# A change to a kernel

A Trainium2 kernel in Tile for eight cores. Each change is traced through the code before it is run; then its result is given, and at the end why.

## The inputs

From the reference program:

~~~python
D_MODEL = 2048
BATCH = 1
SEQ = 512
DEPTH = 1
MEM_LEN = 256
HEAD_DIM = 64
A_WIDTH = 3 * D_MODEL // 8
A_HEADS = A_WIDTH // HEAD_DIM
A_PATTERNS = ((128, 1), (512, 4), (2048, 16))
B_WIDTH = D_MODEL // 4
B_HEADS = B_WIDTH // HEAD_DIM
BLOCK_Q = 128
C_HEADS = 4
C_VW = 3 * D_MODEL // 8
C_DV = C_VW // C_HEADS
C_DK = C_DV // 2
C_KW = C_HEADS * C_DK
C_GATE_RANK = 16
C_GATE_TAU = 16.0
C_CHUNK = 64
MIX_WIDTH = A_WIDTH + B_WIDTH + C_VW
PROJ_SPLITS = (A_WIDTH, A_WIDTH, A_WIDTH, B_WIDTH, B_WIDTH, B_WIDTH, B_HEADS, C_KW, C_KW, C_VW, C_VW, C_GATE_RANK)
PROJ_WIDTH = sum(PROJ_SPLITS)
CROSS_HEADS = 4
CROSS_DH = 128
CROSS_WIDTH = CROSS_HEADS * CROSS_DH
D_FF = ((8 * D_MODEL // 3 + 127) // 128) * 128
CONV_W = 3
REL_BUCKETS = 32
REL_MAX_DIST = 2048
EPS = 1e-6
kernel_name = 'hybrid_dilated_fox_gla_block'
_drawn_inputs = setup_float32
def setup_float32(seed: int = 0) -> dict:
    key = jax.random.key(0)
    ks = jax.random.split(key, 21)
    def nrm(k, shape, scale):
        return jax.random.normal(k, shape, jnp.float32) * scale
    def gain(k, shape):
        return 1.0 + 0.05 * jax.random.normal(k, shape, jnp.float32)
    return {
        'x': nrm(ks[0], (BATCH, SEQ, D_MODEL), 1.0),
        'mem': nrm(ks[1], (BATCH, MEM_LEN, D_MODEL), 1.0),
        'rel_table': nrm(ks[2], (REL_BUCKETS, A_HEADS), 0.5),
        'mem_norm': gain(ks[3], (D_MODEL,)),
        'norm_final': gain(ks[4], (D_MODEL,)),
        'norm_mix': gain(ks[5], (DEPTH, D_MODEL)),
        'w_in': nrm(ks[6], (DEPTH, D_MODEL, PROJ_WIDTH), D_MODEL ** -0.5),
        'f_bias': 3.0 + nrm(ks[7], (DEPTH, B_HEADS), 0.1),
        'c_gate_w2': nrm(ks[8], (DEPTH, C_GATE_RANK, C_KW), C_GATE_RANK ** -0.5),
        'c_gate_b': nrm(ks[9], (DEPTH, C_KW), 0.1),
        'c_norm': gain(ks[10], (DEPTH, C_DV)),
        'w_out': nrm(ks[11], (DEPTH, MIX_WIDTH, D_MODEL), MIX_WIDTH ** -0.5),
        'norm_cross': gain(ks[12], (DEPTH, D_MODEL)),
        'w_cq': nrm(ks[13], (DEPTH, D_MODEL, CROSS_WIDTH), D_MODEL ** -0.5),
        'w_ckv': nrm(ks[14], (DEPTH, D_MODEL, 2 * CROSS_WIDTH), D_MODEL ** -0.5),
        'w_co': nrm(ks[15], (DEPTH, CROSS_WIDTH, D_MODEL), CROSS_WIDTH ** -0.5),
        'norm_ffn': gain(ks[16], (DEPTH, D_MODEL)),
        'w_up': nrm(ks[17], (DEPTH, D_MODEL, 2 * D_FF), D_MODEL ** -0.5),
        'conv_w': nrm(ks[18], (DEPTH, CONV_W, D_FF), CONV_W ** -0.5),
        'conv_b': nrm(ks[19], (DEPTH, D_FF), 0.02),
        'w_down': nrm(ks[20], (DEPTH, D_FF, D_MODEL), D_FF ** -0.5),
    }
def setup_float32(seed=0):
    import zlib
    import numpy as np
    out = dict(_drawn_inputs(seed))
    spreads = {}
    factors = {'mem_norm': 7.73,
     'f_bias': 54.48,
     'c_gate_b': 3.45,
     'c_norm': 2.95,
     'norm_cross': 8.0,
     'conv_b': 36.901,
     'norm_ffn': 8.0}
    for name, (base, spread) in spreads.items():
        noise = np.random.default_rng([zlib.crc32(name.encode()), seed]).standard_normal(out[name].shape)
        drawn = base * np.exp(spread * noise) if base else spread * noise
        out[name] = __import__('jax').numpy.asarray(drawn.astype(out[name].dtype))
    for name, factor in factors.items():
        out[name] = (out[name] * factor).astype(out[name].dtype)
    return out
def setup_inputs():
    return {k: jnp.asarray(v).astype(jnp.bfloat16) for k, v in setup_float32(0).items()}
~~~

## The kernel

This version passes the check below. Parts that the changes do not touch are left out, as marked.

~~~python
import math
import numpy as np
import ml_dtypes
import concourse.bass as bass
from concourse import mybir
G = 2
S, D, KT = 512, 2048, 16
R = S // G
NB = R // 128
NCH = R // 64
RO = R // 8
EPS = 1e-6
# ... lines 13 to 16 left out
BF = mybir.dt.bfloat16
HF = mybir.dt.float16
F32 = mybir.dt.float32
# ... lines 20 to 30 left out
def _bucket(dist):
    d = np.maximum(dist, 1).astype(np.float32)
    large = 16 + (np.log(d / 16) / math.log(2048 / 16) * 16).astype(np.int32)
    return np.where(dist < 16, dist, np.minimum(large, 31)).astype(np.int32)
def _bias_tables():
    t = np.zeros((3, 34, 640), np.float32)
    t[:, 32] = NEG
    for n, top in enumerate((511, 383, 511)):
        for u in range(639):
            d = top - u
            if 0 <= d < S:
                c = int(d <= 128) + int(d % 4 == 0) + int(d % 16 == 0)
                if c:
                    t[n, _bucket(np.array([d]))[0], u] = 1.0
                    hi = np.float32(ml_dtypes.bfloat16(math.log(c)))
# ... lines 46 to 48 left out
class Plan:
    HOP = 0.12
    def __init__(self):
        self.free = {}
        self.flags = {}
        self.slots = {}
        self.ready = 0.0
        self.last = None
        self.queue = []
        self.dma = 0.0
        self.bias = 0.0
    def issue(self, engine, cost, latency=0.0):
        start = max(self.free.get(engine, 0.0), self.ready + (self.HOP if self.last != engine else 0.0))
# ... lines 62 to 69 stand in the diff
            self.dma = max(self.dma, at) + cost
            if f:
                self.flags[f] = self.dma + 2.0
            if f and f == flag:
                break
    def eta(self, flag):
        if flag in self.flags:
            return self.flags[flag]
        t = self.dma
        for at, cost, f in self.queue:
            t = max(t, at) + cost
            if f == flag:
                return t + 2.0
        return None
    def send(self, cost):
        t = self.ready + 0.8
        self.drain(t + 1.0)
        self.dma = max(self.dma, t) + cost
        return self.dma + 1.5
    def add(self, flag, at=None):
        self.flags[flag] = self.ready if at is None else at
    def spawn(self, gen):
        self.threads.append([self.ready, self.last, gen, None, 0.0])
    def run(self, *gens):
        self.threads = threads = [[0.0, None, *(g if isinstance(g, tuple) else (0.0, g))] for g in gens]
        threads[:] = [[t, e, g, None, bias] for t, e, bias, g in threads]
        while threads:
            best = key = None
            for t in threads:
                blocked, at = t[3], t[0]
                if blocked is not None:
                    if isinstance(blocked, str):
                        if not self.slots[blocked]:
                            continue
                    else:
                        etas = [self.eta(f) for f in blocked]
                        if None in etas:
                            continue
                        at = max(at, *etas)
                now = self.free.get("PE", 0.0)
                k = ((max(at, now) if t[4] > 0 else at + t[4]), t[4]) if at <= now else (at, t[4])
                if best is None or k < key:
                    best, key = t, k
            assert best is not None, [t[3] for t in threads]
            if isinstance(best[3], tuple):
                for f in best[3]:
                    if f not in self.flags:
                        self.drain(0.0, f)
                best[0] = max([best[0]] + [self.flags[f] for f in best[3]])
            self.ready, self.last, best[3] = best[0], best[1], None
            try:
                r = next(best[2])
            except StopIteration:
                threads.remove(best)
                continue
            best[0], best[1] = self.ready, self.last
            if isinstance(r, float):
                best[0] = max(best[0], r)
            elif r is not None:
                best[3] = r
class Engine:
    def __init__(self, real, name, plan):
        self._real, self._name, self._plan = real, name, plan
    def __getattr__(self, op):
# ... lines 134 to 136 left out
        def call(*a, **k):
# ... lines 138 to 143 left out
            if self._name == "PE":
                cost = max(n * 0.52e-3 * (4 if op == "matmul" and k["rhs"].dtype == F32 else 1), 0.03)
            elif self._name == "ACT":
                cost, latency = 0.1 + n * 0.84e-3, 0.12
            elif self._name == "POOL":
                cost = 0.1 + n * 1.1e-3
            else:
                src = k.get("in_", k.get("in0", a[1] if len(a) > 1 else None))
                fast = op in ("tensor_copy", "tensor_scalar") and src.space != bass.MemoryType.PSUM
                cost = 0.07 + n * (0.55e-3 if fast else 1.04e-3)
            self._plan.issue(self._name, cost, latency)
# ... lines 155 to 159 left out
def _kernel(tc, ins, outs):
    nc = tc.nc
    F = Plan()
    pool, sync = nc.gpsimd, nc.sync
    pe, dve, act = Engine(nc.tensor, "PE", F), Engine(nc.vector, "DVE", F), Engine(nc.scalar, "ACT", F)
    gp = Engine(nc.gpsimd, "POOL", F)
# ... lines 166 to 171 stand in the diff
    causal_c = nc.inline_tensor(causal.astype(bf16), name="causal_c")
    triu_c = nc.inline_tensor(np.triu(np.ones((64, 64), np.float32)), name="triu_c")
    sel_np = np.zeros((4, 64, 8), np.float32)
    for m in range(4):
        sel_np[m, :, 2 * m:2 * m + 2] = 1.0
    sel_c = nc.inline_tensor(sel_np, name="sel_c")
# ... lines 178 to 181 left out
    const_guard, cp = enter("const", "left")
    wq_guard, wqp = enter("wq", "left")
    pb_guard, pb = enter("attn", "left")
    pa_guard, p1 = enter("proj", "right")
# ... lines 186 to 188 left out
    F.slots = {t: [0.0] * n for t, n in COUNT.items()}
# ... lines 190 to 192 left out
    def slot(tag, shape, dt, name):
# ... lines 194 to 197 left out
        if t > F.ready:
            F.ready = t
# ... lines 200 to 211 left out
    def give(tag):
        F.slots[tag].append(F.ready)
    def wait(*flags):
        if not all(f in F.flags for f in flags):
            yield flags
        F.ready = max([F.ready] + [F.flags[f] for f in flags])
    def until(t):
        if t > F.ready:
            yield float(t)
# ... lines 221 to 225 left out
    def enter_exchange(stream, outs, sems):
        aps = [t[:] for t in outs]
        with tc.collective(replica_groups=GROUPS, shared_outs=aps, sems=sems, stream=stream) as cc:
            cc.wait_entry_barrier(synchronizes=aps)
        return [cc, list(cc.sems)]
    ALL, EACH = dict(repeat="R p f -> S p R f"), dict(rearrange="R p S f -> S p R f")
    def send(block, cost, *parts):
        cc, slots = block
# ... lines 234 to 238 left out
        return F.send(cost)
    def gather(block, dst, src):
        return send(block, size(dst[:]) * 2 / 0.36e6, (dst, src[:], ALL))
# ... lines 242 to 245 left out
    def copy(e, out, in_, scale=None):
        if e is act:
            act.activation(out, in_, ACTF.Copy, scale=1.0 if scale is None else scale)
        elif scale is None:
            dve.tensor_copy(out, in_)
        else:
            dve.tensor_scalar(out=out, in0=in_, scalar1=scale, scalar2=None, op0=ALU.mult)
    wT = [p1.tile([128, KT, 128], BF, name=f"wT{i}") for i in range(3)]
    wT.append(p1.tile([128, KT, 112], BF, name="wT3"))
    wT.append(p1.tile([128, KT, 97], BF, name="wT4"))
    wRc = p1.tile([128, KT, 192], BF, name="wRc")
    O_QA, O_KA, O_VA, O_QB, O_KB, O_VB, O_F = 0, 768, 1536, 2304, 2816, 3328, 3840
    O_CQ, O_CK, O_CV, O_CR, O_GL = 3848, 4232, 4616, 5384, 6152
    ident = cp.tile([128, 128], HF, name="ident")
    identb = p1.tile([128, 128], BF, name="identb")
    grows = cp.tile([32, 128], BF, name="grows")
    gcols = cp.tile([128, 4, KT], BF, name="gcols")
    gains = {n: gcols[:, i, :] for i, n in enumerate(("norm_mix", "mem_norm", "norm_cross", "norm_ffn"))}
    side_t = wqp.tile([128, 2, D], BF, tag="w_co0", bufs=1, name="side")
# ... lines 265 to 267 left out
    pid = sync.partition_id()
    apid = act.partition_id()
    pair = pid // 2
    for b in range(4):
        e, i = ((sync, pid), (act, apid))[b % 2]
        e.dma_start(out=xo[16 * b:16 * b + 16, :], in_=ins["x"][0, bass.ds(i * 16 + b * 128, 16), :])
    sync.dma_start(out=side[64:96, :], in_=ins["mem"][0, bass.ds(pid * 32, 32), :])
    act.dma_start(out=identb[:], in_=identb_c[:, :])
    act.dma_start(out=gains["norm_mix"], in_=ins["norm_mix"][0].rearrange("(p k) -> p k", k=KT))
    act.preload_act_table_set(TABLE)
    act.dma_start(out=gains["mem_norm"], in_=ins["mem_norm"].rearrange("(p k) -> p k", k=KT))
    for i, n in enumerate(("norm_cross", "norm_ffn")):
# ... lines 280 to 293 stand in the diff
    col(wT[3], 96, 16, slice(O_GL, O_GL + 16), "w3")
    col(wT[4], 0, 96, bass.ds(pair * 96 + O_CK, 96))
    qA = pb.tile([64, S], HF, name="qA")
    kA = pb.tile([128, S], HF, name="kA")
    qH = pb.tile([128, G, R // 2], HF, name="qH")
# ... lines 299 to 301 left out
    Cc = [pb.tile([97, R + 1], F32, name=f"Cc{g}") for g in range(G)]
    states = pb.tile([96, G * NCH + 1, 96], F32, name="states")
    eAB = [pb.tile([128, 8, R], HF, name=f"eAB{g}") for g in range(G)]
    eC = [pb.tile([96, 8, R], HF, name=f"eC{g}") for g in range(G)]
# ... lines 306 to 312 stand in the diff
    a2a = [cp.tile([128, 8, 2 * RO], HF, name=f"a2a{g}") for g in range(G)]
    a_outs = [t[:] for t in (*xg, xm, kvT, *ssaC, *eC, *eAB, *eH, *a2a)]
    a_block = tc.collective(replica_groups=GROUPS, shared_outs=a_outs, sems=32, stream="a")
    acc = a_block.__enter__()
    xa = [acc, list(acc.sems)]
# ... lines 318 to 320 left out
    rel = cp.tile([34, 2], BF, name="rel")
    dve.memset(rel[:], 1.0)
    oh = [pb.tile([34, 640], BF, tag=t, bufs=1, name="oh") for t in ("sg", "osb")]
    fb_b = cp.tile([128, 1], BF, name="fb_b")
    cw2 = cp.tile([16, 96], BF, name="cw2")
    cgb_b = cp.tile([96, 1], BF, name="cgb_b")
    cn_bc = cp.tile([64, 96], BF, name="cn_bc")
    cmask = pb.tile([128, 512], BF, name="cmask")
    triu = cp.tile([64, 64], F32, name="triu")
    sel = cp.tile([64, 8], F32, name="sel")
    with nc.allow_non_contiguous_dma(reason="small vectors"):
        pool.dma_start(out=rel[0:32, 0:1], in_=ins["rel_table"][:, bass.ds(ppid, 1)])
        pool.dma_start(out=rel[0:32, 1:2], in_=ins["rel_table"][:, bass.ds(ppair + 8, 1)])
        pool.dma_start(out=oh[0][:], in_=onehot_c[0, :, :])
        pool.dma_start(out=oh[1][:], in_=onehot_c[bass.ds(phalf + 1, 1), :, :].rearrange("a p r -> (a p) r"))
        pool.dma_start(out=ident[:], in_=ident_c[:, :])
        pool.dma_start(out=cw2[:], in_=ins["c_gate_w2"][0, :, bass.ds(ppair * 96, 96)])
        pool.dma_start(out=cgb_b[:], in_=ins["c_gate_b"][0, bass.ds(ppair * 96, 96)].unsqueeze(1))
        pool.dma_start(out=fb_b[:], in_=ins["f_bias"][0:1, bass.ds(ppid, 1)].to_broadcast([128, 1]))
        pool.dma_start(out=triu[:], in_=triu_c[:, :])
        pool.dma_start(out=cmask[:], in_=causal_c[:, :])
        pool.dma_start(out=cn_bc[:], in_=ins["c_norm"][0:1, bass.ds(phalf * 96, 96)].to_broadcast([64, 96]))
        pool.dma_start(out=sel[:], in_=sel_c[bass.ds(ppair, 1), :, :].rearrange("a p r -> (a p) r"))
    acc.wait_entry_barrier(synchronizes=a_outs)
    a_block.__exit__(None, None, None)
    onesb = cp.tile([128, 128], BF, name="onesb")
    dve.memset(onesb[:], 1.0)
    eps_t = cp.tile([128, 1], F32, name="eps_t")
    dve.memset(eps_t[:], EPS)
    onesf = cp.tile([128, 128], F32, name="onesf")
    dve.memset(onesf[:], 1.0)
    fb = cp.tile([128, 1], F32, name="fb")
    cgb = cp.tile([96, 1], F32, name="cgb")
    toe = [pb.tile([128, 512], F32, name=f"toe{h}") for h in range(2)]
    pidv = dve.partition_id()
    halfv = pidv % 2
    halfa = apid % 2
    w_cq = wqp.tile([128, KT, 512], BF, name="w_cq")
# ... lines 359 to 366 stand in the diff
        col(wRc, 96, 96, bass.ds(pid * 96 + O_CR, 96), "wc", after)
        col(wT[2], 0, 64, bass.ds(pid * 64 + O_QB, 64))
        col(wT[2], 64, 64, bass.ds(pid * 64 + O_KB, 64), "w2")
        for t, o in ((0, O_QA), (1, O_KA)):
            col(wT[t], 0, 64, bass.ds(pid * 64 + o, 64))
            col(wT[t], 64, 64, bass.ds(pair * 64 + (o + 512), 64), f"w{t}")
        yield from wait("toe_out")
        wRa = W["a"] = p1.tile([128, KT, 192], BF, tag="wRa", bufs=1, name="wRa")
        col(wRa, 0, 64, bass.ds(pid * 64 + O_VA, 64))
        col(wRa, 64, 64, bass.ds(pair * 64 + (O_VA + 512), 64))
        col(wRa, 128, 64, bass.ds(pid * 64 + O_VB, 64), "wa")
        bulk_load(wck, ins["w_ckv"][0].rearrange("(p k) c -> p k c", k=KT), 1.56, "wck")
        wout = ins["w_out"][0]
        bulk_load(woH[:], wout[512:768, :].rearrange("(r p) c -> p r c", p=64), 0.4)
        t = pb.tile([128, 2, 8, 256], BF, name="wo")
        bulk_load(t[0:64, 0], wout[0:512, :].rearrange("(r p) c -> p r c", p=64), 0.8)
        bulk_load(t[64:128, 0], wout[768:1280, :].rearrange("(r p) c -> p r c", p=64), 0.8)
        bulk_load(t[0:96, 1], wout[1280:2048, :].rearrange("(r p) c -> p r c", p=96), 1.2, "wo")
        wo["AB"], wo["C"] = t[:, 0], t[0:96, 1]
        yield from wait("sss0")
        for k in range(0, KT, 4):
            if k == CQ:
# ... lines 389 to 394 stand in the diff
            sync.dma_start(out=cws[20 + i:21 + i, 64:112], in_=src[bass.ds(pid * FC + 640, 48)].unsqueeze(0))
    def inv_sqrt(out, ss, n):
        act.activation(out, ss, ACTF.Ln, bias=eps_t[0:out.shape[0], :], scale=1.0 / n)
# ... lines 398 to 400 left out
    xv = [t[:].rearrange("p r (k b f) -> p k b r f", b=NB, f=16) for t in xg]
    def blocks(g):
        yield from wait(f"x{g}")
        for k in range(0, KT, 4):
            for b in range(NB):
                o = xc[g][:, k:k + 4, b, :].rearrange("p k (r f) -> p k r f", f=16)
# ... lines 407 to 412 stand in the diff
        junk2 = pb.tile([96, D // 2], BF, tag="sbuf_s", bufs=3, name="junk2")
        ss = pb.tile([96, 4], F32, name="ss")
        act.activation(junk[:], side[:, 0:D // 2], ACTF.Square, accum_out=ss[:, 0:1])
        dve.tensor_tensor_reduce(out=junk2[:], in0=side[:, D // 2:D], in1=side[:, D // 2:D], scale=1.0, scalar=0.0,
                                 op0=ALU.mult, op1=ALU.add, accum_out=ss[:, 1:2])
# ... lines 418 to 420 left out
        dve.tensor_scalar(out=dg[:, 0, :], in0=identb[0:96, 0:96], scalar1=ss[:, 3:4], scalar2=None, op0=ALU.mult)
        dve.scalar_tensor_tensor(out=dg[:, 1, :], in0=identb[0:96, 0:96], scalar=ss[:, 3:4], in1=dg[:, 0, :],
                                 op0=ALU.mult, op1=ALU.subtract)
        ps = []
        for hk in range(2):
# ... lines 426 to 429 left out
            ps.append(p)
        def out(n, halves, gain):
            t = pb.tile([128, KT, 32], HF, tag="pT", bufs=3, name="xn0")
            w = KT // len(halves)
            dst = (*xg, xm)[n]
            for i, p in enumerate(halves):
                k = slice(i * w, i * w + w)
                dve.tensor_tensor(out=t[:, k, :], in0=p, in1=gains[gain][:, k].unsqueeze(2).to_broadcast([128, w, 32]), op=ALU.mult)
                part = slice(i * w * 32, (i + 1) * w * 32)
                F.add(f"x{n}" if i + 1 == len(halves) else f"x{n}a",
                      send(xa, 2.9 / len(halves), (dst[:, :, part], t[:, k, :].rearrange("p k f -> p (k f)"), ALL)))
# ... lines 441 to 446 stand in the diff
        yield from own_rows()
        gt = yield from glp([128, 32], BF, name="gp")
# ... lines 449 to 455 left out
                pe.matmul(p[:, k, :], lhsT=sidek[:, k, :], rhs=dg[:, h, 64:96], start=(h == 0), stop=(h == 1))
        yield
# ... lines 458 to 464 stand in the diff
            for c0 in (0, 320):
                ps = yield from glp([1, 320], name="vecp")
                pe.matmul(ps[:], lhsT=rel[:, h:h + 1], rhs=oh[h][:, c0:c0 + 320], start=True, stop=True)
                dve.tensor_copy(vec[:, c0:c0 + 320], ps[:])
                give("gla")
            v = vec
            src = bass.AP(tensor=v.tensor, offset=v.offset + 127, ap=[list(v.ap[0]), [-1, 128], [1, 512]])
            pool.dma_start(out=toe[h][:], in_=src)
            yield
        F.add("toe", F.ready + 6.0)
        F.add("toe_out", 0.0)
# ... lines 476 to 487 left out
    def rproj(b, w, n):
        yield from wait(f"xc{b // NB}")
        yield from wait(f"w{w}")
        ps = yield from big([128, n], name="rp")
        for k in range(KT):
            pe.matmul(ps[:], lhsT=xc[b // NB][:, k, b % NB, :], rhs=W[w][:, k, :], start=(k == 0), stop=(k == KT - 1))
# ... lines 494 to 496 left out
    def proj_cq(g):
        st = sts[g]
        ps = yield from tproj(g, 3, 112)
        def evacuate():
# ... lines 501 to 507 left out
            F.add(f"gate{g}")
        F.spawn(evacuate())
    def proj_ck(g):
# ... lines 511 to 520 left out
    def proj_rc(b):
        g, j = divmod(b, NB)
# ... lines 523 to 534 left out
    def proj_ra(b):
# ... lines 536 to 563 left out
    def gates(g):
        st = sts[g]
        yield from wait(f"gate{g}", f"ck{g}", *([f"f{g - 1}"] if g else []))
        gate = yield from glp([96, R], name="gate")
# ... lines 568 to 591 left out
    def gla(g):
# ... lines 593 to 618 left out
        at = yield from glp([64, NCH, 64], name="atp")
# ... lines 620 to 634 left out
        yield from wait(*[f"rc{g * NB + j}" for j in range(NB)])
# ... lines 636 to 645 left out
        gp.tensor_tensor(out=sg[:], in0=sg[:], in1=r, op=ALU.mult)
        gp.tensor_tensor(out=sg[:], in0=sg[:], in1=cn_bc[:].unsqueeze(1).to_broadcast([64, NCH, 96]), op=ALU.mult)
# ... lines 648 to 674 left out
        sent = gather(xa, ssa, ss)
        F.add(f"sss{g}")
        gp.tensor_tensor(out=osb[:], in0=osb[:], in1=sg[:], op=ALU.mult)
# ... lines 678 to 695 left out
    def soft_attn(q, k, nk, bias, vcol, dst, last, flag, pT):
# ... lines 697 to 710 left out
        dve.tensor_scalar(out=p[:, 0:nk], in0=p[:, 0:nk], scalar1=sm[:, 1:2], scalar2=None, op0=ALU.mult)
# ... lines 712 to 721 left out
        def values():
# ... lines 723 to 729 left out
            F.add(flag)
# ... lines 731 to 733 left out
    def probs(g, n):
# ... lines 735 to 738 left out
        if not pts:
            pts.append(p1.tile([128, 5, 4, 128], HF, tag="xc0", bufs=1, name="pTs"))
# ... lines 741 to 745 left out
    def attn_b(g, j):
        b = g * NB + j
        yield from wait(f"p2{g}", f"f{g}")
        mix_tiles(g)
        nk = 128 * (b + 1)
        yield from soft_attn(qB[:, b * 128:(b + 1) * 128], kB[:, 0:nk], nk,
                             cmask[:, 384 - 128 * b:384 - 128 * b + nk], 128, mAB[g][64:128, j * 128:(j + 1) * 128], b,
                             f"ab{g}{j}", lambda: probs(g, j))
    def attn_a(g, j):
        b = g * NB + j
        yield from wait(f"p0{g}", f"p1{g}", "toe")
        mix_tiles(g)
        nk = 128 * (b + 1)
        yield from soft_attn(qA[:, b * 128:(b + 1) * 128], kA[0:64, 0:nk], nk,
                             toe[0][:, 384 - 128 * b:384 - 128 * b + nk], 0, mAB[g][0:64, j * 128:(j + 1) * 128], b,
                             f"aa{g}{j}", lambda: probs(g, 2 + j))
    def attn_h(g):
        yield from wait(f"p0{g}", f"p1{g}", "toe")
        mix_tiles(g)
        nk = 256 * (g + 1)
        yield from soft_attn(qH[64:128, g, :], kA[64:128, 0:nk], nk,
                             toe[1][:, 256 - 256 * g:256 - 256 * g + nk], 64, mH[g][:], g * NB + 1,
                             f"ah{g}", lambda: probs(g, 4))
    def chain(*gens):
# ... lines 770 to 776 stand in the diff
        F.add(f"ms{g}")
    Vm = cp.tile([128, 2, 4, 128], HF, name="Vm")
    def memory_kv():
        yield from wait("x2", "wck")
        ps = yield from big([128, 256], name="kvps")
        for k in range(KT):
            pe.matmul(ps[:], lhsT=wck[:, k, :], rhs=xmv[:, k], start=(k == 0), stop=(k == KT - 1))
            if k % 4 == 3:
                yield
        F.add("kvmm")
        def evacuate():
            yield
            kvs = cp.tile([128, 256], HF, name="kvs")
            copy(pick(), kvs[:], ps[:])
            give("big")
            yield from wait("ms0", "msC0")
            F.add("kv", gather(xa, kvT, kvs))
        F.spawn(evacuate())
    xoT = cp.tile([128, KT, 64], BF, name="xoT")
    def own_rows():
        ps = yield from att([128, KT, 64], BF, name="xop")
# ... lines 798 to 813 left out
    xres = [cp.tile([128, KT, RO], F32, name=f"xres{g}") for g in range(G)]
    q4 = cp.tile([128, 4, 160], HF, name="q4")
    dve.memset(q4[:], 0.0)
    ops = {}
    def out_proj(g, part):
# ... lines 819 to 835 left out
        def evacuate():
            src = pb.tile([128, 8, 2 * RO], HF, tag="a2asrc", bufs=2, name="a2asrc")
            copy(pick(), src[:].rearrange("p s (a q) -> p a s q", q=16),
                 ps[:].rearrange("p t (b s q) -> p (t b) s q", b=NB, q=16))
# ... lines 840 to 862 left out
    def gained(g, gain, tag, bufs=1):
# ... lines 864 to 866 left out
    def cross(g):
# ... lines 868 to 886 left out
        dve.scalar_tensor_tensor(out=q4[:, :, 0:RO], in0=qp[:], scalar=128.0 ** -0.5,
                                 in1=rb.unsqueeze(1).to_broadcast([128, 4, RO]), op0=ALU.mult, op1=ALU.mult)
# ... lines 889 to 895 left out
        st = cp.tile([128, 4], F32, tag="crst", bufs=1, name="crst")
        dve.tensor_reduce(out=st[:, 0:1], in_=sp[:], op=ALU.max, axis=AX.X, negate=True)
        yield
        p = cp.tile([128, 256], HF, tag="crp", bufs=1, name="crp")
# ... lines 900 to 903 left out
        dve.tensor_scalar(out=p[:], in0=p[:], scalar1=st[:, 2:3], scalar2=None, op0=ALU.mult)
# ... lines 905 to 909 left out
        pT = cp.tile([128, 2, 128], HF, tag="crpT", bufs=1, name="crpT")
# ... lines 911 to 913 left out
        op = yield from att([128, 4, RO], name="crop")
        for h in range(4):
            for mb in range(2):
                pe.matmul(op[:, h, :], lhsT=Vm[:, mb, h, :], rhs=pT[:, mb, h * RO:(h + 1) * RO], start=(mb == 0), stop=(mb == 1))
        yield
        oT = cp.tile([128, 4, RO], HF, tag="croT", bufs=1, name="croT")
# ... lines 920 to 923 left out
        dp_ = yield from att([128, KT, RO], name="codp")
        for c in range(KT):
            for h in range(4):
                pe.matmul(dp_[:, c, :], lhsT=w_co[h // 2][:, h % 2, c * 128:(c + 1) * 128], rhs=oT[:, h, :], start=(h == 0), stop=(h == 3))
# ... lines 928 to 934 left out
        xg = gained(g, "norm_ffn", "xn")
# ... lines 936 to 938 left out
        try:
            next(rb_gen)
        except StopIteration as e:
# ... lines 942 to 948 stand in the diff
            dve.tensor_tensor(out=t[:, k], in0=xg[:, k], in1=rb.unsqueeze(1).to_broadcast([128, w, RO]), op=ALU.mult)
            F.add((f"x2{g}a", f"x2{g}")[i], send(xb[0], 1.45, (ex[g][:, :, i * w * RO:(i + 1) * w * RO],
                                                             t[:, k].rearrange("p k f -> p (k f)"), ALL)))
        give("cross")
    def split_residual(g):
# ... lines 954 to 963 stand in the diff
        n = 5 * i + t if t < 5 else 20 + i
        return cw[:, n:n + 1]
    def taps():
        yield from wait("wcq")
        ps = yield from glp([128, 24], BF, name="cwp")
        pe.transpose(ps[:], cws[:], identb[:24, :24])
        yield
        dve.tensor_copy(cw[:], ps[:])
        give("gla")
        F.add("taps")
    def consts():
        yield from wait("sx1")
        pool.memset(qB[64:97, :], 0.0)
        pool.memset(kB[64:97, :], 0.0)
        pool.memset(qB[64:65, :], -1.0)
        pool.memset(qB[96:97, :], -1.0)
        pool.memset(Cc[0][:, 0:1], 0.0)
        pool.memset(states[:, 0, :], 0.0)
        dve.tensor_copy(fb[:], fb_b[:])
# ... lines 983 to 989 stand in the diff
                yield from proj_a(g, step)
            else:
                proj, b = step
                yield from (proj(g) if b is None else proj(g * NB + b))
        F.add(f"g{g}")
    def out(g, part):
        yield from wait(*((f"mix{g}", f"opc{g}") if part else (f"mixC{g}", "wo", *([f"op{g - 1}"] if g else []))))
        yield from out_proj(g, part)
# ... lines 998 to 1008 stand in the diff
        pe.matmul(warm[:], lhsT=onesb[:], rhs=onesb[:], start=True, stop=True)
    guards = {}
    def load_co():
        nonlocal w_co
        yield from wait("kvmm", "ms0", "msC0")
        w_co = [wqp.tile([128, 2, D], BF, tag=f"w_co{h}", bufs=1, name=f"w_co{h}") for h in range(2)]
# ... lines 1015 to 1052 stand in the diff
        halo = fp.tile([128, 6, 2], F32, name="halo")
        dve.memset(halo[:], 0.0)
        nf_bc = fp.tile([128, 256], BF, name="nf_bc")
        pool.dma_start(out=nf_bc[:], in_=ins["norm_final"][bass.ds(ppid * 256, 256)].unsqueeze(0).to_broadcast([128, 256]))
# ... lines 1057 to 1065 stand in the diff
            if k == KT // 2:
                yield from wait(f"x2{g}")
            pe.matmul(ps, lhsT=w[:, k, :], rhs=x[:, k], start=(k == 0), stop=(k == KT - 1))
            if k % 4 == 3:
                yield
    def ffn_up(g, tiles):
        x = ex[g][:].rearrange("p r (k b f) -> p k b r f", b=NB, f=16)
        for t in tiles:
            yield from wait(f"wu{t // 2}" if t < 5 else "wum")
            if t < 5:
                ps = yield from big([128, 2, R], name="up")
                c = slice(t % 2 * 128, t % 2 * 128 + 128)
                yield from up_mm(g, ps[:, 0, :], wG[t // 2][:, :, c], x)
                yield from up_mm(g, ps[:, 1, :], wV[t // 2][:, :, c], x)
                gate, val = ps[:, 0, :], ps[:, 1, :]
            else:
# ... lines 1082 to 1094 stand in the diff
            dve.tensor_copy(gs[lo:hi, 0:2], halo[lo:hi, t, :])
            act.copy(gs[lo:hi, 2:R + 2], gate)
            yield
            c1 = fp.tile([128, R], F32, tag="c1", bufs=2, name="c1")
            dve.tensor_scalar(out=c1[lo:hi, :], in0=gs[lo:hi, 0:R], scalar1=tap(0, t)[lo:hi],
                              scalar2=tap(3, t)[lo:hi], op0=ALU.mult, op1=ALU.add)
            dve.scalar_tensor_tensor(out=c1[lo:hi, :], in0=gs[lo:hi, 1:R + 1], scalar=tap(1, t)[lo:hi], in1=c1[lo:hi, :],
                                     op0=ALU.mult, op1=ALU.add)
            dve.scalar_tensor_tensor(out=c1[lo:hi, :], in0=gs[lo:hi, 2:R + 2], scalar=tap(2, t)[lo:hi], in1=c1[lo:hi, :],
                                     op0=ALU.mult, op1=ALU.add)
            dve.tensor_copy(halo[lo:hi, t, :], gs[lo:hi, R:R + 2])
            yield
            sl = fp.tile([128, R], F32, tag="sl", bufs=2, name="sl")
            dve.tensor_scalar(out=sl[lo:hi, :], in0=c1[lo:hi, :], scalar1=-40.0, scalar2=None, op0=ALU.max)
            act.activation(sl[lo:hi, :], sl[lo:hi, :], ACTF.Exp, scale=-1.0)
            act.activation(sl[lo:hi, :], sl[lo:hi, :], ACTF.Ln, bias=1.0)
            act.activation(sl[lo:hi, :], sl[lo:hi, :], ACTF.Exp, scale=-1.0)
# ... lines 1112 to 1123 stand in the diff
        yield from until(sent)
        ps = yield from glp([128, NB, 256], HF, name="slabp")
        dv = d[:].rearrange("p r (t b q) -> p t b r q", t=2, b=NB)
        dc = fp.tile([128, 2, NB, 8, 16], HF, tag="slabc", bufs=1, name="slabc")
# ... lines 1128 to 1130 left out
        for t in range(2):
            for b in range(NB):
                pe.transpose(ps[:, b, t * 128:(t + 1) * 128], dc[:, t, b].rearrange("p r q -> p (r q)"), ident[:])
        yield
        s = fp.tile([128, NB, 256], F32, name=f"slab{g}")
# ... lines 1136 to 1138 left out
        F.add(f"slab{g}")
    def ffn_down(g):
        for _ in range(NB):
# ... lines 1142 to 1156 stand in the diff
        F.add(f"down{g}")
    def tail(g, j, ps):
        z = fp.tile([128, 256], F32, tag="fz", bufs=2, name="fz")
        yf = fp.tile([128, 129], F32, tag="y", bufs=2, name="y")
        y = yf[:, 0:128].bitcast(BF)
        junk = fp.tile([128, 256], F32, tag="fjunk", bufs=2, name="fjunk")
# ... lines 1163 to 1165 left out
        dve.tensor_tensor(out=y, in0=z[:], in1=nf_bc[:], op=ALU.mult)
        yield
        ye = yes[g][j]
        yield from until(send(xcx[0], 1.5, (ye, yf[:], ALL)))
        tot = fp.tile([128, 2], F32, tag="ftot", bufs=2, name="ftot")
# ... lines 1171 to 1175 left out
        o = ye[:, :, 0:128].bitcast(BF)
        for r in range(0, 8, 4):
            dve.tensor_scalar(out=o[:, r:r + 3, :], in0=o[:, r:r + 3, :], scalar1=tot[:, 1:2], scalar2=None, op0=ALU.mult)
# ... lines 1179 to 1181 left out
    def run_tails(j):
        for g in range(G):
            yield from wait(f"down{g}{j}")
            yield from tail(g, j, dps[g][j])
    dps = [[], []]
    def residuals():
        yield from wait("x20", "dn")
# ... lines 1189 to 1195 stand in the diff
        gd.__exit__(None, None, None)
~~~

## The check

Each version is built for the chip and then run in the instruction-level simulator with its race detector on. The run must end, and the outputs must be finite and agree with the reference within bounds. A version can fail by a data race, a semaphore race, a deadlock, NaN or inf, wrong values, a read of memory that it has not written, or a refusal by the build. The simulator fills memory that was never written with NaN and refuses most reads of bytes that still belong to an earlier tile. Tile gives a tile its slot at its first write; tiles of one tag take their slots in the order in which the code first writes them, while other ready work may be reordered; a deadlock over slots is found when the kernel is built.

## Change 1, to the kernel above

~~~diff
--- before.py
+++ after.py
@@ -62,8 +62,8 @@
         self.free[engine] = start + cost
         self.ready = start + cost + latency
         self.last = engine
-    def load(self, cost, flag=None):
-        self.queue.append((self.ready, cost, flag))
+    def load(self, cost, flag=None, at=None):
+        self.queue.append((self.ready if at is None else at, cost, flag))
     def drain(self, until, flag=None):
         while self.queue and (flag or max(self.dma, self.queue[0][0]) <= until):
             at, cost, f = self.queue.pop(0)
@@ -166,6 +166,7 @@
     bf16 = ml_dtypes.bfloat16
     onehot_c = nc.inline_tensor(_bias_tables(), name="onehot_c")
     eye = np.eye(128, dtype=np.float32)
+    odd_c = nc.inline_tensor(np.repeat(np.eye(2, dtype=np.float32)[:, None], 48, 1), name="odd_c")
     ident_c = nc.inline_tensor(eye.astype(np.float16), name="ident_c")
     identb_c = nc.inline_tensor(eye.astype(bf16), name="identb_c")
     causal = np.where(np.arange(512)[None, :] <= np.arange(128)[:, None] + 384, 0.0, NEG).astype(np.float32)
@@ -280,14 +281,14 @@
         act.dma_start(out=grows[i * KT:(i + 1) * KT, :], in_=ins[n][0].rearrange("(k p) -> k p", p=128))
     F.dma = 4.4
     bulk = []
-    def bulk_load(out, in_, cost=1.56, flag=None, after=None):
+    def bulk_load(out, in_, cost=1.56, flag=None, after=None, at=None):
         i = sync.dma_start(out=out, in_=in_)
         depth = 3 if len(bulk) < 20 else 2
         for dep in ([bulk[-depth]] if len(bulk) >= depth else []) + ([after] if after is not None else []):
             tc.add_manual_dep(i.ins, dep.ins.name, mybir.DependencyInfo(
                 mybir.DependencyClass.Sync, mybir.DependencyReason.DATA), reason="bulk loads")
         bulk.append(i)
-        F.load(cost, flag)
+        F.load(cost, flag, at)
     def col(t, lo, n, src, flag=None, after=None):
         bulk_load(t[:, :, lo:lo + n], w_in[:, :, src], max(0.9, n * 1.46 / 64), flag, after)
     col(wT[3], 0, 96, bass.ds(pair * 96 + O_CQ, 96))
@@ -306,7 +307,7 @@
     eH = [pb.tile([64, 8, R // 2], HF, name=f"eH{g}") for g in range(G)]
     woH = pb.tile([64, 4, 256], BF, name="woH")
     ssaC = [pb.tile([64, 8, NCH], F32, name=f"ssaC{g}") for g in range(G)]
-    xg = [p1.tile([128, 8, KT * RO], HF, name=f"xg{g}") for g in range(G)]
+    xg = [wqp.tile([128, 8, KT * RO], HF, name=f"xg{g}") for g in range(G)]
     xc = [p1.tile([128, KT, NB, 128], HF, tag=f"xc{g}", bufs=1, name=f"xc{g}") for g in range(G)]
     xm = wqp.tile([128, 8, KT * 32], HF, tag="w_co1", bufs=1, name="xm")
     kvT = cp.tile([128, 8, 256], HF, name="kvT")
@@ -359,8 +360,8 @@
     wo, W = {}, {"c": wRc}
     CQ = 8
     def loads():
-        yield from wait("x1")
-        after = xa[0].last_trigger
+        yield from wait("sx1")
+        after = triggers[0]
         with nc.allow_non_contiguous_dma(reason="one gate column"):
             col(wT[4], 96, 1, bass.ds(pid + O_F, 1), "w4", after)
         col(wRc, 0, 96, bass.ds(pid * 96 + O_CV, 96), None, after)
@@ -389,6 +390,7 @@
                 yield from wait("ms0", "msC0")
             bulk_load(w_cq[:, k:k + 4, :], ins["w_cq"][0].rearrange("(k p) c -> p k c", p=128)[:, k:k + 4, :],
                       1.56, "wcq" if k == 12 else None)
+        sync.dma_start(out=odd[:], in_=odd_c[bass.ds(pid % 2, 1), :, :].rearrange("a p r -> (a p) r"))
         for i in range(4):
             src = ins["conv_w"][0, i] if i < 3 else ins["conv_b"][0]
             sync.dma_start(out=cws[5 * i:5 * i + 5, :], in_=src[bass.ds(pid * FC, 640)].rearrange("(t p) -> t p", p=128))
@@ -407,6 +409,7 @@
                 gp.tensor_copy(o, xv[g][:, k:k + 4, b])
             yield
         F.add(f"xc{g}")
+    triggers = []
     def prep():
         yield from until(6.4)
         junk = pb.tile([96, D // 2], BF, tag="sbuf_s", bufs=3, name="junk")
@@ -441,6 +444,7 @@
         for n in range(2):
             out(n, [p[:, :, n * 32:n * 32 + 32] for p in ps], "norm_mix")
             F.add(f"sx{n}")
+            triggers.append(xa[0].last_trigger)
             yield
         give("att")
         give("att")
@@ -458,7 +462,7 @@
         out(2, [p[:]], "mem_norm")
         give("att")
     def toeplitz():
-        yield from wait("x0")
+        yield from wait("gate1")
         vecs = p1.tile([1, 2, 640], F32, tag="wRa", bufs=1, name="vec")
         for h in range(2):
             vec = vecs[:, h, :]
@@ -770,7 +774,7 @@
         for g in gens:
             yield from g
     def attention(g):
-        return [chain(attn_h(g), attn_b(g, 1)), attn_a(g, 0), chain(attn_b(g, 0), attn_a(g, 1))]
+        return [chain(attn_b(g, 1), attn_b(g, 0), attn_h(g)), attn_a(g, 0), attn_a(g, 1)]
     def send_mix(g):
         yield from wait(f"ab{g}0", f"ab{g}1", f"aa{g}0", f"aa{g}1", f"ah{g}")
         F.add(f"mix{g}", send(xa, 1.9, (eAB[g], mAB[g][:], ALL), (eH[g], mH[g][:], ALL)))
@@ -942,7 +946,7 @@
             rb = e.value
         yield
         t = cp.tile([128, KT, RO], HF, tag="x2T", bufs=2, name="x2T")
-        yield from wait("fu")
+        yield from wait("exb")
         w = KT // 2
         for i in range(2):
             k = slice(i * w, i * w + w)
@@ -954,10 +958,11 @@
         h = fp.tile([128, 8, 2 * RO], HF, tag="x2src", bufs=2, name="x2src")
         act.copy(h[:].rearrange("p r (t f) -> p (r t) f", t=2), xres[g][:])
         return x2s[g], exchange(xcx[0], x2s[g], h)
-    ex = {}
+    ex = xg
     xb, xcx, xd, x2s = [None], [None], [None], []
     fpool = [None]
     cws = cp.tile([24, 128], BF, name="cws")
+    odd = cp.tile([48, 2], F32, name="odd")
     cw = cp.tile([128, 24], F32, name="cw")
     dve.memset(cws[:], 0.0)
     def tap(i, t):
@@ -983,7 +988,7 @@
         dve.tensor_copy(cgb[:], cgb_b[:])
         yield
     ORDER = (((proj_cq, None), (proj_ck, None), (proj_rc, 0), (proj_rc, 1), 2, 0, 1, (proj_ra, 0), (proj_ra, 1)),
-             ((proj_cq, None), (proj_ck, None), (proj_rc, 0), (proj_rc, 1), 2, 0, 1, (proj_ra, 0), (proj_ra, 1)))
+             ((proj_cq, None), (proj_ck, None), 2, 0, 1, (proj_rc, 0), (proj_rc, 1), (proj_ra, 0), (proj_ra, 1)))
     def project(g):
         for step in ORDER[g]:
             if step in (0, 1, 2):
@@ -998,11 +1003,11 @@
         F.add(f"op{g}" if part else f"opc{g}")
     def ffn():
         yield from wait("x20a")
-        yield from ffn_up(0, range(6))
+        yield from ffn_up(0, TILES[0])
         yield from wait("x21a")
-        yield from ffn_up(1, range(1))
+        yield from ffn_up(1, TILES[1][:1])
         yield from ffn_down(0)
-        yield from ffn_up(1, range(1, 6))
+        yield from ffn_up(1, TILES[1][1:])
         yield from ffn_down(1)
     warm = plain("big", [128, 128], F32, "warm")
     for _ in range(24):
@@ -1015,38 +1020,45 @@
         for k in range(4):
             bulk_load(w_co[k // 2][:, k % 2, :], ins["w_co"][0].rearrange("(k p) c -> p k c", p=128)[:, k, :],
                       1.56, "wco" if k == 3 else None)
+    def open_ffn():
+        yield from wait("g0", "g1", "xc0", "xc1")
+        xb[0] = enter_exchange("b", ex, 4)
+        F.add("exb")
     def switch_up():
         nonlocal wV, wG, wM
         yield from wait("g0", "g1", "kvmm", "taps", "ab10", "ab11", "aa10", "aa11", "ah1")
         pa_guard.__exit__(None, None, None)
         guards['fu'], fu = enter("ffu", "right", reuse_waits="tile")
-        for g in range(G):
-            ex[g] = fu.tile([128, 8, KT * RO], HF, name=f"ex{g}")
-        xb[0] = enter_exchange("b", [ex[0], ex[1]], 4)
         COLS = ((0, 256), (256, 256), (512, 128))
-        wG, wV = [], []
-        for c, n in COLS:
-            wG.append(fu.tile([128, KT, n], BF, name=f"wG{c}"))
-            wV.append(fu.tile([128, KT, n], BF, name=f"wV{c}"))
-        wM = fu.tile([128, KT, 112], BF, name="wM")
+        wG, wV = [None] * 3, [None] * 3
+        wM = None
+        for w, c in ((wG, 0), (wV, 0), (wG, 2), (wV, 1), (None, 0), (wG, 1), (wV, 2)):
+            if w is None:
+                wM = fu.tile([128, KT, 112], BF, name="wM")
+            else:
+                w[c] = fu.tile([128, KT, COLS[c][1]], BF, name=f"wu{c}")
         w_up = ins["w_up"][0].rearrange("(k p) c -> p k c", p=128)
         dve.memset(wM[:, :, 48:64], 0.0)
         for i, (c, n) in enumerate(COLS):
             for w, o in ((wG, FF), (wV, 0)):
                 for k in range(0, KT, 8):
                     bulk_load(w[i][:, k:k + 8, :], w_up[:, k:k + 8, bass.ds(pid * FC + (o + c), n)], 1.56,
-                              f"wu{i}" if w is wV and k else None)
+                              f"wu{i}" if w is wV and k else None, at=F.flags["p11"] + 3.0 if i == 0 else None)
         bulk_load(wM[:, :, 0:48], w_up[:, :, bass.ds(pid * FC + 640, 48)], 1.1)
         bulk_load(wM[:, :, 64:112], w_up[:, :, bass.ds(pid * FC + (FF + 640), 48)], 1.1, "wum")
         F.add("fu")
     def switch_down():
-        nonlocal fp, wD, wDm, halo, nf_bc, ea
+        nonlocal fp, wD, wDm, amm, ep, halo, nf_bc, ea
         yield from wait("op0", "op1", "a2a0", "a2a1", "Vm", "wo")
         pb_guard.__exit__(None, None, None)
         guards['dn'], fp = enter("dn", "left", reuse_waits="tile")
         wD = fp.tile([128, 8, 5, 256], BF, name="wD")
-        wDm = fp.tile([48, 8, 256], BF, name="wDm")
-        ea = [fp.tile([128 if t < 5 else 48, 8, R], BF, name=f"ea{t}") for t in range(6)]
+        wDm = fp.tile([112, 4, 256], BF, name="wDm")
+        dve.memset(wDm[32:64], 0.0)
+        amm = fp.tile([112, R], BF, name="amm")
+        dve.memset(amm[32:64], 0.0)
+        ep = fp.tile([112, 4, R], BF, name="ep")
+        ea = [fp.tile([128 if t < 5 else 112, 8, R], BF, name=f"ea{t}") for t in range(6)]
         x2s.extend(fp.tile([128, 8, 2 * RO], HF, name=f"x2slab{g}") for g in range(G))
         yes.extend([fp.tile([128, 8, 129], F32, name=f"ye{g}{j}") for j in range(NB)] for g in range(G))
         xcx[0] = enter_exchange("c", [*ea, *x2s, *yes[0], *yes[1]], 12)
@@ -1057,9 +1069,10 @@
         wdn = ins["w_down"][0].rearrange("(r q) c -> r q c", q=FC)
         for r in range(8):
             bulk_load(wD[:, r, :, :], wdn[r, 0:640, :].rearrange("(t p) c -> p t c", p=128), 1.0)
-        bulk_load(wDm[:], wdn[:, 640:688, :].rearrange("r p c -> p r c"), 0.6, "wd")
+        for a in range(2):
+            bulk_load(wDm[64 * a:64 * a + 48], wdn[a:8:2, 640:688, :].rearrange("r p c -> p r c"), 0.4, "wd" if a else None)
         F.add("dn")
-    wV = wG = wM = w_co = fp = wD = wDm = halo = nf_bc = ea = None
+    wV = wG = wM = w_co = fp = wD = wDm = amm = ep = halo = nf_bc = ea = None
     yes = []
     def up_mm(g, ps, w, x):
         for k in range(KT):
@@ -1082,13 +1095,15 @@
                 ps = yield from big([112, R], name="upm")
                 yield from up_mm(g, ps[:], wM[:], x)
                 gate, val = ps[64:112, :], ps[0:48, :]
-            post[6 * g + t] = (g, t, gate, val)
+            post[g, t] = gate, val
             F.add(f"up{g}{t}")
+    TILES = ((0, 1, 2, 3, 4, 5), (0, 1, 2, 3, 5, 4))
     post = {}
     def ffn_act(half):
         for n in range(half, 12, 2):
-            yield from wait(f"up{n // 6}{n % 6}", "dn")
-            g, t, gate, val = post[n]
+            g, t = n // 6, TILES[n // 6][n % 6]
+            yield from wait(f"up{g}{t}", "dn")
+            gate, val = post[g, t]
             m, lo = (128, 0) if t < 5 else (48, 64)
             hi = lo + m
             gs = fp.tile([128, R + 2], F32, tag="gs", bufs=2, name="gs")
@@ -1112,12 +1127,23 @@
             yield
             sv = fp.tile([128, R], F32, tag="sv", bufs=2, name="sv")
             dve.tensor_tensor(out=sv[0:m, :], in0=c1[lo:hi, :], in1=sl[lo:hi, :], op=ALU.mult)
-            am = fp.tile([m, R], BF, tag=f"am{m}", bufs=2, name="am")
-            dve.tensor_tensor(out=am[:], in0=val, in1=sv[0:m, :], op=ALU.mult)
+            if t < 5:
+                am = fp.tile([128, R], BF, tag="am", bufs=2, name="am")
+                dve.tensor_tensor(out=am[:], in0=val, in1=sv[0:m, :], op=ALU.mult)
+            else:
+                am = amm
+                for a in range(2):
+                    dve.scalar_tensor_tensor(out=am[64 * a:64 * a + 48, :], in0=val, scalar=odd[0:48, a:a + 1], in1=sv[0:m, :],
+                                             op0=ALU.mult, op1=ALU.mult)
             give("big")
             if g:
                 yield from wait("down0")
-            F.add(f"ea{g}{t}", gather((xcx, xd)[g][0], ea[t], am))
+            sent = gather((xcx, xd)[g][0], ea[t], am)
+            if t == 5:
+                yield from until(sent)
+                pairs = ea[5][:].rearrange("p (m a) f -> p m a f", a=2)
+                gp.tensor_tensor(out=ep[:], in0=pairs[:, :, 0], in1=pairs[:, :, 1], op=ALU.add)
+            F.add(f"ea{g}{t}", None if t == 5 else sent)
     slab = {}
     def residual(g):
         d, sent = split_residual(g)
@@ -1142,15 +1168,17 @@
             t = yield from att([128, 256], name="down")
             dps[g].append(t)
         yield from wait("wd")
-        for t, j in [(t, j) for t in range(3) for j in range(NB)] + [(t, j) for j in range(NB) for t in range(3, 6)]:
+        order = TILES
+        T = order[g]
+        for t, j in [(t, j) for t in T[:3] for j in range(NB)] + [(t, j) for j in range(NB) for t in T[3:]]:
             yield from wait(f"ea{g}{t}")
-            for r in range(8):
-                pe.matmul(dps[g][j][:], lhsT=ea[t][:, r, j * 128:(j + 1) * 128],
+            for r in range(8 if t < 5 else 4):
+                pe.matmul(dps[g][j][:], lhsT=(ea[t] if t < 5 else ep)[:, r, j * 128:(j + 1) * 128],
                           rhs=wD[:, r, t, :] if t < 5 else wDm[:, r, :],
-                          start=(t == 0 and r == 0), stop=(t == 5 and r == 7))
+                          start=(t == 0 and r == 0), stop=(t == order[g][-1] and r == 7 - 4 * (t == 5)))
                 if r % 4 == 3:
                     yield
-            if t == 5:
+            if t == order[g][-1]:
                 F.add(f"down{g}{j}")
         if g == 0:
             xd[0] = enter_exchange("d", ea, 6)
@@ -1189,7 +1217,7 @@
         yield from residual(0)
         yield from wait("x21")
         yield from residual(1)
-    F.run(prep(), consts(), taps(), load_co(), loads(), toeplitz(), blocks(0), blocks(1), project(0), (4.0, project(1)), (2.0, memory_kv()),
+    F.run(prep(), consts(), taps(), load_co(), open_ffn(), loads(), toeplitz(), blocks(0), blocks(1), project(0), (4.0, project(1)), (2.0, memory_kv()),
           out(0, 0), out(0, 1), (5.0, out(1, 0)), out(1, 1), (6.0, ffn()), *attention(0), gla(0), send_mix(0), values_mem(), switch_up(), (-20.0, cross(0)), *attention(1), gla(1), gates(0), gates(1),
           send_mix(1), cross(1), switch_down(), ffn_act(0), ffn_act(1), residuals(), run_tails(0), run_tails(1))
     for gd in (guards["dn"], guards["fu"], psum_guard, wq_guard, const_guard):
~~~

### Trace

1. The hunks in diff order.
   - `Plan.load`, `bulk_load`: an `at` argument, used by the timing model only.
   - `odd_c`: DRAM constant [2,48,2]. `odd`: SBUF [48,2] F32, loaded in `loads()`.
   - `xg` moves from `p1` to `wqp`, and `ex = xg` replaces two tiles of `fu`.
   - `loads()` waits for `sx1` and depends on `triggers[0]`. `toeplitz` waits for `gate1`.
   - `attention`, `ORDER[1]` and the g=1 FFN tile order (`TILES`) change.
   - `open_ffn` enters exchange "b", and `cross` waits for `exb`.
   - `switch_up` allocates `wG`, `wV`, `wM` in a loop, `wG` and `wV` with new names.
   - `switch_down`: `wDm` becomes [112,4,256], with new `amm` and `ep`; `ea[5]` has 112 rows.
   - `ffn_act` writes `amm` through `odd` and adds pairs into `ep`. `ffn_down` uses four matmuls for tile 5.

2. The paired tail tile. `np.repeat(np.eye(2)[:, None], 48, 1)` is [2,48,2], so on core pid `odd[:, a]` is 1 exactly when a = pid % 2. The loop writes `am[0:48]` and `am[64:112]`: one holds the core's rows, the other zeros. Then `ep[:, m] = ea[5][:, 2m] + ea[5][:, 2m+1]`, so rows 0:48 hold core 2m and rows 64:112 hold core 2m+1. `wdn[a:8:2]` into `wDm[64 * a:64 * a + 48]` puts source 2m+a at index m, which matches. Every value has zero added to it, so bf16 loses nothing.

3. Are rows 48:64 ever unwritten? `dve.memset(amm[32:64], 0.0)` and `dve.memset(wDm[32:64], 0.0)` cover them. Rows 32:48 are overwritten afterwards, and Tile orders overlapping writes. `ep` rows 48:64 are 0+0. K = 112 on both matmul operands. The gather sends all 112 rows, so no NaN enters here.

4. Operand legality. In the new `scalar_tensor_tensor`, `val` is PSUM and `sv`, `odd` are SBUF, all starting at partition 0; the output starts at 0 or 64. That is one PSUM tensor input, within the Trainium skill's PSUM limit for VectorE, and the SBUF operands share a quadrant. The `gp.tensor_tensor` operands are all SBUF, so GpSimd's ban from PSUM is not touched.

5. Is `odd` written before it is read? Its DMA is traced after the `w_cq` loop with no yield between. `taps` waits for `wcq`, `switch_up` waits for `taps`, and the FFN tiles need `wu*` or `wum` loads, so the write comes first.

6. Reuse of `amm` and `ep` for g=1. `amm` is one tile; its second write waits for the first send's read, which Tile tracks. `ep` is rewritten after `wait("down0")`, added after the g=0 matmuls. `xd[0] = enter_exchange("d", ea, 6)` also follows them, so a remote write into `ea[5]` comes after the local reads.

7. The new tile order. Half 0 takes g0 tiles 0,2,4 and g1 tiles 0,2,5; half 1 takes 1,3,5 and 1,3,4. Could g1 tile 5 in half 0 read `halo` before half 1 wrote it for g0? Half 0 at n=6 stops at `wait("down0")`, which needs `ea05`; n=10 comes later. Tile 4 closes the same way through n=7. Bank start: both orders begin with t=0, r=0. Stop: g=0 ends at t=5, r=3 and g=1 at t=4, r=7. Both agree with the loops.

8. `ex = xg`. The second collective may overwrite `xg` only after every core has finished reading it. `open_ffn` waits for `g0`, `g1`, added after the projections, some of which read `xv` directly, and for `xc0`, `xc1`, set after `blocks` has read all of `xv`; the entry barrier synchronizes `ex`. Two sends for each g make 4 for `sems=4`. `cross` waits for `exb` before using `xb[0]`. In `cross`, `xg = gained(...)` is local and does not disturb `ex`. The 16 KiB moves between pools and leaves `fu`, so the total does not grow.

9. `triggers[0]`: `F.add("sx1")` is followed by the append with no yield, and the n=0 entry already exists. `F.flags["p11"]`: `switch_up` waits for `aa10`, whose thread waited for `p11`, so the key exists.

10. `toeplitz` after `gate1`. `proj_cq(1)` needs `w3` and `x1`, neither of them behind `toe_out`, so `loads()` is not caught in a circle. `oh` holds tags `sg` and `osb`, which `gla(0)` seems to take over after `rc0`, `rc1`; those need `wc` and two earlier projections, while `cq(1)` can run while `ck(0)` waits for `w4`. The lines in `gla` are left out; nothing printed makes this a failure.

11. `switch_up` allocation. The loop pairs are (wG,0), (wV,0), (wG,2), (wV,1), wM, (wG,1), (wV,2), and each weight tile is made by `w[c] = fu.tile([128, KT, COLS[c][1]], BF, name=f"wu{c}")` with no tag. The names are wu0, wu0, wu2, wu1, wM, wu1, wu2. Each name occurs twice; before they were `wG0`, `wV0`, `wG256` and so on, all distinct. Does the name decide the slot? An untagged tile here takes its name as tag, and tiles of one tag that pass no `bufs` of their own share the pool's `bufs` slots. The printed code leans on it: `toe{h}`, `Cc{g}`, `xres{g}` are live together, untagged, with distinct names, while equal names such as `oh` carry distinct tags. `enter`'s `bufs` is left out; one slot for each name is what single-use persistent tiles suggest.

12. Consequence with one slot. `wG[0]` is loaded first and takes slot wu0. `wV[0]`'s first write is a bulk load needing that slot, freed only after the last reader of `wG[0]`: `up_mm` for g=1, t=1. Tile (g=0, t=0) reads `wG[0]` and then `wV[0]`, and its PSUM slot is given back only after `val` is used. `ffn_up(1, TILES[1][1:])` comes after `ffn_down(0)`, which needs every g=0 activation, hence `wV[0]`. So the load of `wV[0]` waits for matmuls that wait for the load. wu1 and wu2 have the same circle. With two slots for each name this would close.

13. The rest. The attention chains only reorder independent pieces behind their own waits, and `ORDER[1]` delays the `rc` projections that `gla(1)` waits for. The pair arithmetic, halo order, `ex` reuse and PSUM flags all close. What remains is the doubled `wu{c}` names: if the pool keeps one slot for a name, the slot cycle is certain on every schedule and is found at the build. The doubt is the unseen pool setting. The forecast is a deadlock over the `wu` slots.

Verdict before the run: it deadlocks (chance of passing: 40 in 100).

### Result

The version deadlocked.

~~~text
concourse.bass_interp.DeadlockException: Deadlock detected!
Tile wu0_1370 (needed by I-1379, InstDMACopy from kernel.py::285) is waiting for a slot of tag 'wu0' (without tag= or offset=, a tile's tag is its name) of pool 'ffu' (bufs=1); all of that tag's slots are held by wu0_1369.
If the tiles on a line above must be live at the same time, raise bufs= for their tag or give some of them another tag.
Core 0, ins I-1380, InstDMACopy from kernel.py::285 deadlocked waiting for instruction I-1379, InstDMACopy from kernel.py::285 to start in instruction I-1380
Core 0, ins I-1381, InstDMACopy from kernel.py::285 deadlocked waiting for instruction I-1379, InstDMACopy from kernel.py::285 to complete in instruction I-1381
Core 0, ins I-1384, InstDMACopy from kernel.py::285 deadlocked waiting for instruction I-1381, InstDMACopy from /opt
~~~

## Trying a fix

Step 11 named the doubled names and step 12 the circle. The message supplies the unseen setting: pool `ffu` has bufs=1, `wu0_1369` is `wG[0]`, and `wu0_1370` is `wV[0]`, wanted by the load I-1379 of line 285. All six weight tiles need distinct names; wu1 and wu2 repeat the slip.

~~~diff
--- before.py
+++ after.py
@@ -1037,5 +1037,5 @@
                 wM = fu.tile([128, KT, 112], BF, name="wM")
             else:
-                w[c] = fu.tile([128, KT, COLS[c][1]], BF, name=f"wu{c}")
+                w[c] = fu.tile([128, KT, COLS[c][1]], BF, name=f"w{'G' if w is wG else 'V'}{c}")
         w_up = ins["w_up"][0].rearrange("(k p) c -> p k c", p=128)
         dve.memset(wM[:, :, 48:64], 0.0)
~~~

The names become wG0, wV0, wG2, wV1, wM, wG1 and wV2, so no weight load waits for another tile's slot. Three more slots take 20 KiB a partition, at 8, 8 and 4 KiB; the earlier kernel held the same weights plus 16 KiB of `ex` in this pool, while `xg` now takes that space on the left. The main risk is a second fault in the early exchange or the paired tail, hidden so far; the trace found both sound. Chance of passing: 82 in 100.

The patched version passed the check.

The run confirms the cause: with six distinct names the build ends and the values agree; nothing was run on a chip. The patch cures the fault with no added order. It gives up no overlap and no part of the change. The early exchange and the paired tail passed together with the rest; no run tested either alone. No other printed place shows the slip.

## Why change 1 failed

In an SBUF pool a tile without `tag=` or `offset=` takes its name as tag, and tiles of one tag share that tag's `bufs` slots; the message itself states the first half and gives the slot count. A pair of weights that one FFN tile reads in turn, with a later tile still to read the first by matmuls that wait for the second's load, cannot share one slot. The earlier kernel was protected by `wG{c}` and `wV{c}` with the column offset in each name, so every weight tile had a slot of its own.

On a chip. The build stops while the instructions are being ordered, so no program exists and nothing reaches a chip.

The trace in hindsight. The forecast was right. Steps 11 and 12 decided it: the doubled `wu{c}` names, then the circle through `ffn_down(0)`. Step 11 guessed the pool setting, since `enter`'s `bufs` is left out, and read the tag from the name; the message settles both. Its sentence that each name occurs twice holds for `wu0`, `wu1` and `wu2` only; `wM` occurs once. Step 10 rested on left-out lines of `gla`; the patched version shows that the new `toeplitz` wait does not fail this check.

To carry over. When tile allocations are folded into a loop, write out the name each trip produces: in an SBUF pool, tiles of one name without `tag=` or `offset=` share that name's `bufs` slots, and if more of them than `bufs` must be live together the build deadlocks. Here `bufs` was 1, so two were too many.
